# A change to a kernel

A Trainium2 kernel in Tile. Each change is traced through the code before it is run; then its result is given, and at the end why.

## The inputs

From the reference program:

~~~python
D_MODEL = 2048
BATCH = 1
SEQ = 512
DEPTH = 2
N_A_LAYERS = DEPTH // 2
N_B_LAYERS = DEPTH - N_A_LAYERS
SSM_WIDTH = D_MODEL // 2
SSM_GROUP = 16
SSM_GROUPS = SSM_WIDTH // SSM_GROUP
SSM_STATE = 64
DT_MIN = 0.001
DT_MAX = 0.1
N_HEADS = 16
HEAD_DIM = 128
N_KV_HEADS = 4
HEADS_PER_KV = N_HEADS // N_KV_HEADS
ATTN_WIDTH = N_HEADS * HEAD_DIM
KV_WIDTH = N_KV_HEADS * HEAD_DIM
N_BRANCH = 3
CMP_BLOCK = 32
CMP_STRIDE = 16
SEL_BLOCK = 64
N_SELECT = 16
WINDOW = 512
Q_BLOCK = 64
B_IN_WIDTH = ATTN_WIDTH * (1 + N_BRANCH) + N_BRANCH * N_HEADS
LN_EPS = 1e-5
DEEPNORM_ALPHA = (2 * DEPTH) ** 0.25
DEEPNORM_BETA = (8 * DEPTH) ** -0.25
MASK_VALUE = -1e30
FORCE_SCORE = 1e6
kernel_name = "yoco_s5_nsa_deepnorm_trunk"
~~~

The reference program's inputs, by name, type and shape:

~~~text
x: float32 [1, 512, 2048]
a_w_in: float32 [1, 2048, 2048]
a_lam_re: float32 [1, 64, 64]
a_lam_im: float32 [1, 64, 64]
a_log_dt: float32 [1, 64]
a_b_re: float32 [1, 64, 64, 16]
a_b_im: float32 [1, 64, 64, 16]
a_c_re: float32 [1, 64, 16, 64]
a_c_im: float32 [1, 64, 16, 64]
a_d: float32 [1, 1024]
a_w_glu: float32 [1, 1024, 1024]
a_b_glu: float32 [1, 1024]
a_w_out: float32 [1, 1024, 2048]
kv_w: float32 [2048, 3072]
cmp_pos_k: float32 [32, 128]
cmp_w1_k: float32 [4096, 128]
cmp_w2_k: float32 [128, 128]
cmp_pos_v: float32 [32, 128]
cmp_w1_v: float32 [4096, 128]
cmp_w2_v: float32 [128, 128]
b_w_in: float32 [1, 2048, 8240]
b_w_out: float32 [1, 2048, 2048]
ln_g: float32 [2, 2048]
ln_b: float32 [2, 2048]
~~~

## The kernel

This version passes the check below. Parts that the changes do not touch are left out, as marked.

~~~python
import math
from collections import deque
from contextlib import ExitStack
import numpy as np
import concourse.bass as bass
import concourse.tile as tile
from concourse import mybir
from concourse.masks import make_identity
F32 = mybir.dt.float32
F32R = mybir.dt.float32r
I32 = mybir.dt.int32
AF = mybir.ActivationFunctionType
OP = mybir.AluOpType
AX = mybir.AxisListType
PSUM = bass.MemoryType.PSUM
DRAM = bass.MemoryType.DRAM
T = 512
D = 2048
KD = D // 128
E = 1024
KE = E // 128
G = 64
GP = 8
L = 8
NCH = T // L
NH = 16
NKV = 4
ALPHA = 4.0 ** 0.25
LN_EPS = 1e-5
NEG = -1e30
MAGIC = 12582912.0
class Weights:
    RAW, HL = 3, 3
    def __init__(self, nc, pool, units):
        self.nc, self.pool, self.units = nc, pool, units
        self.extra, self.side, self.whole = {}, {}, set()
        self.pool_units = set()
        self.by_dma = set()
        self.raw, self.hl = {}, {}
        self.nd = self.ns = 0
    def _dma(self):
        i = self.nd
        ap = self.units[i]
        t = self.pool.tile([128, 1024], F32, tag="wr", name="wr", bufs=self.RAW)
        n = ap.shape[1]
        self.nc.sync.dma_start(t[:, :n], ap)
        self.raw[i] = t
        self.nd += 1
    def _split(self):
# ... lines 50 to 52 left out
        if i in self.side:
            pool, k = self.side[i]
            t = pool.tile([128, k, 2 * (n // k)], F32R, name="wside")
            h, l = t[:, :, :n // k], t[:, :, n // k:]
            r = r[:, :n].rearrange("p (k m) -> p k m", k=k)
            self.nc.scalar.copy(h, r)
            self.nc.vector.tensor_tensor(l, r, h.bitcast(F32), OP.subtract)
            self.hl[i] = t
            self.ns += 1
            return
        pool, tag, bufs = self.extra.get(i, (self.pool, "", self.HL))
        hl = pool.tile([128, 2, 1024], F32R, tag="hl" + tag, name="hl", bufs=bufs)
        h, l = hl[:, 0], hl[:, 1]
        self.nc.scalar.copy(h[:, :n], r[:, :n])
        if i in self.by_dma:
            self.nc.scalar.mul(l[:, :n], h[:, :n].bitcast(F32), -1.0)
            self.nc.gpsimd.dma_start(l[:, :n], self.units[i], accum_op=OP.add)
        else:
            eng = self.nc.gpsimd if i in self.pool_units else self.nc.vector
            eng.tensor_tensor(l[:, :n], r[:, :n], h[:, :n].bitcast(F32), OP.subtract)
        self.hl[i] = hl if i in self.whole else (h, l)
        self.ns += 1
    def ahead(self, i, loads=RAW - 1):
        i = min(i, len(self.units) - 1)
        while self.ns <= i:
            while self.nd <= min(self.ns + loads, len(self.units) - 1):
                self._dma()
            self._split()
        while self.nd <= min(self.ns + loads, len(self.units) - 1):
            self._dma()
    def get(self, i, ahead=2, loads=RAW - 1):
        self.ahead(i + ahead, loads)
        return self.hl.pop(i)
class Background:
    def __init__(self, lanes, in_turn=False):
        self.order = (lambda i: i) if in_turn else (lambda i: self.ready[i])
        self.lanes = [deque() for _ in range(lanes)]
        self.ready = [0] * lanes
        self.now = 0
    def add(self, lane, gen):
        self.lanes[lane].append(gen)
    def advance(self, lane):
        q, ended = self.lanes[lane], False
        while q:
            try:
                gap = next(q[0])
            except StopIteration:
                q.popleft()
                ended = True
                continue
            if gap is False:
                return ended
            self.ready[lane] = self.now + (GAP if gap is None else gap)
            return True
        return ended
    def step(self):
        for lane in sorted(range(len(self.lanes)), key=self.order):
            if self.advance(lane):
                return True
        return False
    def tick(self, n=3, most=1):
        self.now += n
        for lane in sorted(range(len(self.lanes)), key=self.order):
            if self.ready[lane] <= self.now and self.advance(lane):
                most -= 1
                if not most:
                    return
    def drain(self):
        while self.step():
            pass
        assert not any(self.lanes)
GAP = 18
REST = 21
GS = (12, 24, 24, 24, 24, 21, 24)
GC = (18, 18, 18)
GV = (24, 24, 24, 24, 24, 24)
LANES = (0, 2, 3, 1)
TICK = (3, 1)
def emit(tc, A, out):
    nc = tc.nc
    V, S, P, PE, SP = nc.vector, nc.scalar, nc.gpsimd, nc.tensor, nc.sync
    units, index = [], {}
    def add_units(name, ap, lo=0):
        for i in range(ap.shape[0]):
            index[name, i] = len(units)
            units.append(ap[i])
    units += [A["w_in_a"][0][:, :512], A["w_in_a"][0][:, 512:]] + [A["w_in_a"][i] for i in range(1, 8)]
    for what in L0_TILES:
        index[what] = len(units)
        n = what[1] - 4 if what[0] == "u" else 4 + what[1]
        units += [A["w_in_b"][2 * n], A["w_in_b"][2 * n + 1]]
    add_units("w_glu", A["w_glu"])
    index["w_out"] = len(units)
    units += [A["w_out"][4 * cc + i] for cc, _ in OUT0 for i in range(4)]
    seq = layer1_sequence()
    for what in seq:
        index[what] = len(units)
        if what[0] == "gate":
            units.append(A["w_gate"][0])
        elif what[0] == "cmp":
            units.append(A["cmp_w1"][what[1], what[2]])
        else:
            ap = A["kv_w"] if what[0] == "kv" else A["b_w_in"]
            n = what[1] * NKV + what[2] if what[0] == "kv" else what[1] if what[0] == "q" \
                else NH + what[1] * NH + what[2]
            units += [ap[2 * n], ap[2 * n + 1]]
    index["b_w_out"] = len(units)
    units += [A["b_w_out"][8 * cc + i] for cc, _ in OUT1 for i in range(8)]
    with ExitStack() as top:
        const = top.enter_context(tc.tile_pool(name="const", reuse_waits="tile", bufs=1))
        wp = top.enter_context(tc.tile_pool(name="wp", reuse_waits="tile", bufs=1))
        xp = top.enter_context(tc.tile_pool(name="xp", reuse_waits="tile", bufs=1))
        dram = top.enter_context(tc.tile_pool(name="dram", bufs=1, space=DRAM))
        W = Weights(nc, wp, units)
        W.by_dma.update(range(DMA_FROM, index["w_glu", 0]))
        c = Core(tc, A, W, index, const, xp)
        c.scope, c.dram = top, dram
        sz_d = dram.tile([KE, 128, T], F32, name="sz_d")
        x1_d = dram.tile([4, 128, D], F32, name="x1_d")
        y_d = dram.tile([NH, 128, T], F32, name="y_d")
        with ExitStack() as sc:
            yh, yl, yscope = layer0_in(c, sc, sz_d)
        with yscope, ExitStack() as sc:
            xh, xl = project_out(c, sc, index["w_out"], OUT0, KE, yh, yl, lambda k: None, A["x"], A["ln_g"][0],
                                 A["ln_b"][0], x1_d, True)
        with ExitStack() as sc:
            y = layer1_in(c, sc, seq, xh, xl, y_d)
        with ExitStack() as sc:
            y.pool = sc.enter_context(tc.tile_pool(name="yr", reuse_waits="tile", bufs=5, side="right"))
            project_out(c, sc, index["b_w_out"], OUT1, NH, y.h, y.l, y.prep, x1_d, A["ln_g"][1], A["ln_b"][1], out, False)
class Core:
    def __init__(self, tc, A, W, index, const, xp):
        self.tc, self.nc, self.A, self.W, self.index, self.xp = tc, tc.nc, A, W, index, xp
        self.ident = const.tile([128, 128], F32, name="ident")
        make_identity(self.nc, self.ident)
    def mm3(self, o, sh, sl, mh, ml, start, stop):
        PE = self.nc.tensor
        PE.matmul(o, sh, mh, start=start, stop=False)
        PE.matmul(o, sh, ml, start=False, stop=False)
        PE.matmul(o, sl, mh, start=False, stop=stop)
    def split(self, src, h, l):
        self.nc.scalar.copy(h, src)
        self.nc.vector.tensor_tensor(l, src, h.bitcast(F32), OP.subtract)
def horner(V, out, x, c):
    V.tensor_scalar(out, x, c[-1], None, OP.mult)
    for k in range(len(c) - 2, -1, -1):
        V.scalar_tensor_tensor(out, out, c[k], x, OP.add, OP.mult)
# ... lines 200 to 219 left out
    for _ in range(4):
# ... lines 221 to 250 left out
def paced(gen, gap):
    for _ in gen:
        yield gap
PAD = 16 * (L - 1)
class S5:
    def __init__(self, c, sc, gT, bg):
        tc = c.tc
        self.bg, self.U = bg, {}
        self.u_d = c.dram.tile([8, GP, 16, L, NCH], F32, name="u_d")
        self.y_d = c.dram.tile([8, L, 16, GP, NCH], F32, name="ys_d")
        self.c, self.tc, self.nc, self.A, self.ident, self.gT = c, tc, tc.nc, c.A, c.ident, gT
        self.p1 = sc.enter_context(tc.tile_pool(name="s5p", reuse_waits="tile", bufs=1, side="right"))
        self.tb = sc.enter_context(tc.tile_pool(name="s5t", reuse_waits="tile", bufs=1, side="right"))
        self.ps = sc.enter_context(tc.tile_pool(name="s5ps", reuse_waits="tile", bufs=1, space=PSUM, side="right"))
        self.tab, self.raw, self.rot = {}, {}, {}
        self.summed = self.done = -1
        self.turned = False
        self.banks = False
        self.k_d = c.dram.tile([8, GP, 16, PAD + 128], F32, name="k_d")
        zero = self.tb.tile([64, PAD], F32, tag="ta", name="zero")
        self.nc.gpsimd.memset(zero, 0.0)
        self.nc.gpsimd.dma_start(self.k_d[:, :, :, :PAD].rearrange("t g c n -> (t g) c n"),
                                 zero.unsqueeze(1).to_broadcast([64, 16, PAD]))
    def load(self, ct):
        if ct >= 8 or ct in self.raw:
            return
        raw = self.tb.tile([128, 4, GP, 16], F32, tag="raw", name="raw", bufs=2)
        self.nc.gpsimd.dma_start(raw, self.A["bc"][ct])
        dk = self.tb.tile([16, GP, 16], F32, tag="dk", name="dk", bufs=2)
        self.nc.gpsimd.dma_start(dk, self.A["d"][ct].partition_broadcast(16))
        self.raw[ct] = raw, dk
    def params(self):
        nc, A, p1 = self.nc, self.A, self.p1
        V, S, P, SP = nc.vector, nc.scalar, nc.gpsimd, nc.sync
        scratch = self.tb.tile([128, 18, G], F32, tag="W1", name="scratch", bufs=2)
        pw = self.tb.tile([128, 17 * G], F32, tag="tb", name="pw")
        slot = iter(range(18))
        def new(nm):
            return scratch[:, next(slot)]
        lr, li, ld = new("lr"), new("li"), new("ld")
        for h in range(2):
            P.dma_start(lr[64 * h:64 * h + 64], A["lam_re"])
            P.dma_start(li[64 * h:64 * h + 64], A["lam_im"])
        P.dma_start(ld, A["log_dt"].partition_broadcast(128))
        sg = p1.tile([128, 1], F32, name="sg")
        V.memset(sg[0:64], 1.0)
        V.memset(sg[64:128], -1.0)
        self.sg = sg
        dt, x, mag, th = new("dt"), new("x"), new("mag"), new("th")
        a, b, c, d = new("ta"), new("tb"), new("tc"), new("td")
        e = new("te")
        ni = new("ni").bitcast(I32)
        yield
        yield from exp_f32(V, ld, a, b, c, ni, dt)
        V.tensor_tensor(x, lr, dt, OP.mult)
        V.tensor_tensor(th, li, dt, OP.mult)
        sn, cs = new("sn"), new("cs")
        yield from sincos_f32(V, th, a, b, c, d, e, sn, cs)
# ... lines 309 to 312 left out
        X = pw[:, 512:].rearrange("p (g n) -> p g n", n=9)
        Y = p1.tile([128, G, 9], F32, name="Y")
        Xs = p1.tile([128, G, 9], F32, name="Xs")
# ... lines 316 to 320 left out
        yield
        V.tensor_tensor(a, lr, lr, OP.mult)
        V.tensor_tensor(b, li, li, OP.mult)
        V.tensor_tensor(a, a, b, OP.add)
        inv = x
# ... lines 326 to 328 left out
        cr = p1.tile([128, G], F32, name="cr")
        sci = p1.tile([128, G], F32, name="sci")
        V.tensor_tensor(a, am1, lr, OP.mult)
        V.tensor_tensor(b, ai, li, OP.mult)
        V.tensor_tensor(a, a, b, OP.add)
        V.tensor_tensor(cr, a, inv, OP.mult)
        V.tensor_tensor(a, ai, lr, OP.mult)
        V.tensor_tensor(b, am1, li, OP.mult)
        V.tensor_tensor(a, a, b, OP.subtract)
        V.tensor_tensor(a, a, inv, OP.mult)
# ... lines 339 to 361 left out
        m8 = p1.tile([128, G], F32, name="m8")
# ... lines 363 to 367 left out
    def turns(self, cs, sn, c, u0, u1, u2, u3, d, e):
        P, p1 = self.nc.gpsimd, self.p1
        RB = p1.tile([128, 2, G, 8], F32, name="RB")
        RA = p1.tile([128, 2, G, 4], F32, name="RA")
# ... lines 372 to 398 left out
        t = self.tb.tile([128, 2, G, 8], F32, tag="rt1", name="rtmp")
        def turn(Co, So, C, Sn, cn, sn_, t):
            P.tensor_tensor(t[:, 0], Sn, sn_, OP.mult)
            P.tensor_tensor(t[:, 1], C, sn_, OP.mult)
            P.tensor_tensor(Co, C, cn, OP.mult)
            P.tensor_tensor(Co, Co, t[:, 0], OP.subtract)
            P.tensor_tensor(So, Sn, cn, OP.mult)
            P.tensor_tensor(So, So, t[:, 1], OP.add)
# ... lines 407 to 416 left out
        self.nsb = p1.tile([128, G, 8], F32, name="nsb")
# ... lines 418 to 420 left out
    def rotation(self, ct):
        V, S, tb = self.nc.vector, self.nc.scalar, self.tb
        gs = slice(ct * GP, ct * GP + GP)
        M = NCH // 2
        CS = tb.tile([128, 2, GP, NCH], F32, tag="CS", name="CS")
        t = tb.tile([128, 2, GP, M], F32, tag="rt1", name="rt1")
# ... lines 427 to 429 left out
        late = CS[:, :, :, M:]
# ... lines 431 to 438 left out
    def tables(self, ct):
        nc, tb = self.nc, self.tb
        V, S, P, PE, SP = nc.vector, nc.scalar, nc.gpsimd, nc.tensor, nc.sync
        gs = slice(ct * GP, ct * GP + GP)
        t = {}
        def new(nm, shape, bufs=1, tag=None):
            t[nm] = tb.tile([128] + shape, F32, tag=tag or nm, name=nm, bufs=bufs)
            return t[nm]
# ... lines 447 to 453 left out
        ta, tb_ = new("ta", [GP, 9, 16]), new("tb", [GP, 9, 16])
# ... lines 455 to 464 left out
        kd = tb.tile([16, GP, 16], F32, tag="kd", name="kd")
# ... lines 466 to 483 left out
        kp = tb.tile([16, GP, L, 16], F32, tag="kp", name="kp")
        kps = self.ps.tile([16, GP * 128], F32, tag="y", name="kps")
# ... lines 486 to 503 left out
        for half in range(2):
            qps = self.ps.tile([128, 4, 128], F32, tag="tp", name="qps", bufs=2)
# ... lines 506 to 510 left out
    def bring(self, ct):
        SP = self.nc.sync
        yield 12
        while self.summed < ct - 2:
            yield False
        U = self.tb.tile([128, GP, NCH], F32, tag="U", name="U", bufs=2)
        SP.dma_start(U, self.u_d[ct].rearrange("g c s k -> (c s) g k"))
        self.U[ct] = U
        yield 2
    def land(self, ct):
        yield 12
        self.nc.sync.dma_start(self.gT[:, ct].rearrange("p (s k) -> p s k", s=L),
                                self.y_d[ct].rearrange("s c g k -> (c g) s k"))
        yield 12
        self.done = ct
        yield 2
    def apply(self, ct):
        nc, tb = self.nc, self.tb
        V, S, P, PE, SP = nc.vector, nc.scalar, nc.gpsimd, nc.tensor, nc.sync
        U, t = self.U.pop(ct), self.tab.pop(ct)
        C, Sn = self.rot.pop(ct)
        def turn(o, x, y, op):
            for i in (0, 64):
                V.tensor_tensor(o[i:i + 64], x[i:i + 64], y[64 - i:128 - i], op)
        s1 = self.ps.tile([128, GP, NCH], F32, tag="s1", name="s1", bufs=2)
# ... lines 536 to 539 left out
        e1 = tb.tile([128, GP, NCH], F32, tag="e1", name="e1")
        e2 = tb.tile([128, GP, NCH], F32, tag="e2", name="e2")
        H = tb.tile([128, GP, NCH], F32, tag="H", name="H")
        M8 = tb.tile([128, GP, NCH], F32, tag="M8", name="M8")
# ... lines 544 to 549 left out
        def fl(z):
            return z.rearrange("p g k -> p (g k)")
# ... lines 552 to 556 left out
        V.tensor_tensor(e2[:, :, 1:], H[:, :, :n], Sn[:, :, :n], OP.mult)
        turn(e1[:, :, 1:], e1[:, :, 1:], e2[:, :, 1:], OP.add)
        yield
        ys = self.ps.tile([128, GP, NCH], F32, tag="s1", name="yps", bufs=2)
        for g in range(GP):
            PE.matmul(ys[:, g], t["Tz"][:, g].rearrange("p t c -> p (t c)"), U[:, g], start=True, stop=False)
            PE.matmul(ys[:, g], t["W1"][:, g, 1:9].rearrange("p t c -> p (t c)"), e1[:, g], start=False, stop=True)
            if g % 2 and g < 7:
                yield
        self.summed = ct
        gy = tb.tile([128, GP, NCH], F32, tag="H", name="gy")
# ... lines 568 to 571 left out
    def chain(self):
        yield from paced(self.params(), PACE)
        t, p, r = self.tables(0), self.tables(1), self.rotation(0)
        for what in START:
            if what == "r":
                while not self.turned:
                    yield False
                next(r)
            elif what == "b":
                while not self.banks:
                    yield False
            elif what in "tp":
                next({"t": t, "p": p}[what])
            yield SLOT
        for ct in range(8):
            while ct not in self.U:
                yield False
            a = self.apply(ct)
            r = self.rotation(ct + 1) if ct < 7 else iter(())
            t = p
            p = self.tables(ct + 2) if ct < 6 else iter(())
            for step in CYCLE.split():
                for what in step:
                    next({"a": a, "t": t, "p": p, "r": r}[what], None)
                yield SLOT
XL_DVE = (0, 1, 10, 11, 12, 13, 14, 15)
TPACE = 8
PACE = 9
DMA_FROM = 11
EARLY = 2
ESPLIT = -4
UA = 1
SLOT = 3
START = 'ttttttb....ttttt.rprppp'
CYCLE = 'a a t a t a tt t rt ar a t a p a p ap p'
L0_TILES = [('u', 4), ('z', 0), ('u', 5), ('z', 1), ('u', 6), ('z', 2), ('z', 3), ('u', 7), ('z', 4), ('z', 5), ('z', 6), ('z', 7)]
def layer0_in(c, sc, sz_d):
    tc, nc, A, W, index, mm3, split = c.tc, c.nc, c.A, c.W, c.index, c.mm3, c.split
    V, S, P, PE, SP = nc.vector, nc.scalar, nc.gpsimd, nc.tensor, nc.sync
    xh = c.xp.tile([128, KD, T], F32R, tag="xh", name="xh")
    xl = c.xp.tile([128, KD, T], F32R, tag="xl", name="xl")
    left = ExitStack()
    g_p = left.enter_context(tc.tile_pool(name="gp", reuse_waits="tile", bufs=1))
    gT = g_p.tile([128, KE, T], F32, name="gT")
    pj = left.enter_context(tc.tile_pool(name="pj", reuse_waits="tile", bufs=2, space=PSUM))
    right = ExitStack()
    st = right.enter_context(tc.tile_pool(name="st", reuse_waits="tile", bufs=1, side="right"))
    bg = Background(4)
    s5 = S5(c, right, gT, bg)
    def z_out(n, ps):
        z = st.tile([128, T], F32, tag="z", name="z", bufs=2)
        S.activation(z, ps, AF.Tanh, scale=0.5)
        yield 9
        V.scalar_tensor_tensor(z, z, 1.0, ps, OP.add, OP.mult)
        SP.dma_start(sz_d[n], z)
        yield 1
    def u_out(n, ps):
        S.copy(gT[:, n].rearrange("p (s k) -> p s k", s=L), ps.rearrange("p (k s) -> p s k", s=L)[:, ::-1])
    def u_back(n):
        S.dma_start(s5.u_d[n].rearrange("g c s k -> (g c) (s k)"), gT[:, n])
        bg.add(1, s5.bring(n))
    def by_time(a):
        return a.rearrange("p (s k) -> p k s", s=L)
    def split_g(k):
        split(by_time(gT[:, k]), *(z.rearrange("p (k s) -> p k s", s=L) for z in gs[k]))
    spare = ("z", "z", "U", "U", "e1", "e2", "H")
    xr = {}
    def load_x(k):
        if k < KD:
            i = k % len(spare)
            pool = st if i < 2 else s5.tb
            xr[k] = pool.tile([128, T], F32, tag=spare[i], name="xr", bufs=spare.count(spare[i]))
            SP.dma_start(xr[k], A["xT"][k])
    bg.add(0, s5.chain())
    pss = [pj.tile([128, T], F32, tag="ps", name="ps") for _ in range(2)]
    pss += [s5.ps.tile([128, T], F32, tag="tp", name="ps", bufs=2) for _ in range(2)]
    load_x(0)
    W.ahead(0, 0)
    for k in (1, 2):
        load_x(k)
    for u, ks in enumerate([(0,), (1,)] + [(k, k + 1) for k in range(2, KD, 2)]):
        h, l = W.get(u, 0, 1)
        for k in ks:
            load_x(k + 3)
            x = xr.pop(k)
            S.copy(xh[:, k], x)
            (V if k in XL_DVE else P).tensor_tensor(xl[:, k], x, xh[:, k].bitcast(F32), OP.subtract)
            if k == ks[-1]:
                W.ahead(u + 1)
            for n in range(4):
                lo = 512 * (k - ks[0]) + 128 * n
                ns = slice(lo, lo + 128)
                mm3(pss[n], h[:, ns], l[:, ns], xh[:, k], xl[:, k], k == 0, k == KD - 1)
                bg.tick()
    for n in range(4):
        u_out(n, pss[n])
        if n == UA:
            W.ahead(10)
    for n in range(4):
        u_back(n)
    s5.banks = True
    gs = [tuple(g_p.tile([128, T], F32R, tag=f"g{k}{z}", name="g") for z in "hl") for k in range(EARLY)]
    for what in L0_TILES:
# ... lines 675 to 677 left out
        ps = pj.tile([128, T], F32, tag="ps", name="ps")
        for u in range(2):
            h, l = W.get(index[what] + u, 1)
            for k in range(8):
                if k == 2:
                    W.ahead(index[what] + u + 2)
                kk = 8 * u + k
                ks = slice(k * 128, k * 128 + 128)
                mm3(ps, h[:, ks], l[:, ks], xh[:, kk], xl[:, kk], kk == 0, kk == 15)
                bg.tick(3, 2)
        n = what[1]
# ... lines 689 to 691 left out
        else:
            bg.add(3, z_out(n, ps))
            bg.advance(3)
    gh = c.xp.tile([128, KE, T], F32R, tag="xh", name="gh")
    gl = c.xp.tile([128, KE, T], F32R, tag="xl", name="gl")
    gs += [(gh[:, k], gl[:, k]) for k in range(EARLY, KE)]
    pss, hls = [], []
    for n in range(2):
        pss.append(pj.tile([128, T], F32, tag="ps", name="ps"))
        hls.append(W.get(index["w_glu", n], 1))
    for k in range(KE):
        while s5.done < k:
            bg.step()
        if k >= EARLY:
            split_g(k)
        for n in range(2):
            h, l = hls[n]
            ks = slice(k * 128, k * 128 + 128)
            mm3(pss[n], h[:, ks], l[:, ks], *gs[k], k == 0, k == KE - 1)
        bg.tick(6)
    bg.drain()
    right.close()
    c.first = c.scope.enter_context(tc.tile_pool(name="first", reuse_waits="tile", bufs=1, side="right")).tile([128, 2, T], F32, name="first")
    yscope = ExitStack()
    y_p = yscope.enter_context(tc.tile_pool(name="yp", reuse_waits="tile", bufs=1, side="right"))
    yh = y_p.tile([128, KE, T], F32R, name="yh")
    yl = y_p.tile([128, KE, T], F32R, name="yl")
    gt = left.enter_context(tc.tile_pool(name="gst", reuse_waits="tile", bufs=2))
    bias = gt.tile([128, KE], F32, name="bias", bufs=1)
# ... lines 721 to 723 left out
    def load_z(n):
        if n < KE:
            zs[n] = gt.tile([128, T], F32, tag="z", name="z", bufs=3)
            SP.dma_start(zs[n], sz_d[n])
    load_z(0)
    load_z(1)
    for n in range(KE):
# ... lines 731 to 733 left out
        else:
            h, l = W.get(index["w_glu", n])
            ps = pj.tile([128, T], F32, tag="ps", name="ps")
            for k in range(KE):
                ks = slice(k * 128, k * 128 + 128)
                mm3(ps, h[:, ks], l[:, ks], *gs[k], k == 0, k == KE - 1)
        z = zs.pop(n)
        zk = z.rearrange("p (k s) -> p k s", s=L)
        V.scalar_tensor_tensor(zk, zk, 0.25, by_time(gT[:, n]), OP.mult, OP.mult)
        sig = gt.tile([128, T], F32, tag="sig", name="sig")
        S.activation(sig, ps, AF.Tanh, scale=0.5, bias=bias[:, n:n + 1])
        V.scalar_tensor_tensor(sig, sig, 1.0, z, OP.add, OP.mult)
        split(sig, yh[:, n], yl[:, n])
    left.close()
    return yh, yl, yscope
OUT0 = [(cc, (0, 1, 2, 3)) for cc in range(4)]
OUT1 = [(cc, (0, 1, 2, 3)) for cc in range(4)]
def project_out(c, sc, u0, steps, K, yh, yl, prep, x_res, ln_g, ln_b, x_out, turn):
    tc, nc, W, mm3, split, ident = c.tc, c.nc, c.W, c.mm3, c.split, c.ident
    V, S, P, PE, SP = nc.vector, nc.scalar, nc.gpsimd, nc.tensor, nc.sync
    st = sc.enter_context(tc.tile_pool(name="ost", reuse_waits="tile", bufs=1))
    pj = sc.enter_context(tc.tile_pool(name="opj", reuse_waits="tile", bufs=6, space=PSUM))
    pt = sc.enter_context(tc.tile_pool(name="opt", reuse_waits="tile", bufs=2, space=PSUM))
    n_u = K // 2
    u1 = u0 + len(steps) * n_u
    n_x = n_u - (2 if turn else 3)
    for i in range(n_x):
        W.extra[u1 - n_u + i] = (st, "x", n_x)
        if turn:
            W.extra[u1 + 1 + i] = (st, "x", 2)
    gb = st.tile([128, D], F32, name="gb")
    bb = st.tile([128, D], F32, name="bb")
    P.dma_start(gb, ln_g.partition_broadcast(128))
    P.dma_start(bb, ln_b.partition_broadcast(128))
    v = st.tile([128, 4, D], F32, name="v")
    stats = st.tile([128, 4, 4, 6], F32, name="stats")
    mv = st.tile([128, 4, 2], F32, name="mv")
    rs = st.tile([128, 4, 3], F32, name="rs")
    eps = st.tile([128, 1], F32, name="eps")
    P.memset(eps, LN_EPS)
    if turn:
        W.pool_units.update(u1 + i for i in OPOOL)
    res = {}
    n_res = 3 if turn else 2
    xq = [(cc, t) for cc, ts in steps for t in ts]
    def load_res():
        if xq:
            cc, t = xq.pop(0)
            xr = st.tile([128, 512], F32, tag="xr", name="xr", bufs=n_res)
            SP.dma_start(xr, x_res[t, :, cc * 512:cc * 512 + 512])
            res[cc, t] = xr
    for _ in range(n_res):
        load_res()
    def add(cc, t, ps):
        cs = slice(cc * 512, cc * 512 + 512)
        V.scalar_tensor_tensor(v[:, t, cs], res.pop((cc, t)), ALPHA, ps, OP.mult, OP.add)
        V.bn_stats(stats[:, t, cc], v[:, t, cs])
        load_res()
    if turn:
        xh = c.xp.tile([128, KD, T], F32R, tag="xh", name="x1h")
        xl = c.xp.tile([128, KD, T], F32R, tag="xl", name="x1l")
    turned = [0] * 4
    fg = FG[turn]
    def finish(t):
        V.bn_aggr(mv[:, t], stats[:, t])
        r, q, nb = (rs[:, t, i:i + 1] for i in range(3))
        S.activation(r, mv[:, t, 1:2], AF.Sqrt, bias=eps)
        vs, gs, bs = ([z[:, cc * 512:cc * 512 + 512] for cc in range(4)] for z in (v[:, t], gb, bb))
        how = LN_HOW[turn][t]
        late = []
        early = [cc for cc in range(4) if how[cc] != "p"]
        for i, cc in enumerate(early):
            V.scalar_tensor_tensor(vs[cc], vs[cc], mv[:, t, 0:1], gs[cc], OP.subtract, OP.mult)
            if i % 2:
                yield fg[0]
            if i == (len(early) - 1 if turn else 1):
                V.reciprocal(r, r)
                V.tensor_scalar(q, mv[:, t, 1:2], LN_EPS, r, OP.add, OP.mult)
                V.tensor_scalar(q, q, r, -0.5, OP.mult, OP.mult)
                V.tensor_scalar(r, q, 1.5, r, OP.add, OP.mult)
                if "p" in how:
                    V.tensor_scalar(nb, mv[:, t, 0:1], r, -1.0, OP.mult, OP.mult)
        for cc in sorted(range(4), key=lambda cc: "pmd".index(how[cc])):
            if how[cc] == "d":
                V.scalar_tensor_tensor(vs[cc], vs[cc], r, bs[cc], OP.mult, OP.add)
# ... lines 819 to 841 left out
        for cc in range(4):
            tp = pt.tile([128, 4, 128], F32, name="tp")
            for i in range(4):
                PE.transpose(tp[:, i], vs[cc][:, i * 128:i * 128 + 128], ident)
            h, l = (z[:, 4 * cc:4 * cc + 4, ts] for z in (xh, xl))
            S.copy(h, tp)
            yield fg[3]
            V.tensor_tensor(l, tp, h.bitcast(F32), OP.subtract)
            turned[t] += 1
    bg = Background(4, True)
    def done(cc, t, ps):
        add(cc, t, ps)
        if cc == 3:
            bg.add(t, finish(t))
            bg.advance(t)
    for step, (cc, tiles) in enumerate(steps):
        us = u0 + step * n_u
        ps = {t: pj.tile([128, 512], F32, tag="ps", name="ps") for t in tiles}
        def part(u, t, h, l):
            for k2 in range(2):
                k = 2 * u + k2
                ks = slice(k2 * 512, k2 * 512 + 512)
                ts = slice(t * 128, t * 128 + 128)
                mm3(ps[t], yh[:, k, ts], yl[:, k, ts], h[:, ks], l[:, ks], k == 0, k == K - 1)
                bg.tick(3, 2)
        last = step == len(steps) - 1
        for u in range(0 if last else n_u):
            if step == 0 and u == 2:
                S.activation(rs[:, 0, 0:1], eps, AF.Sqrt)
            if step == 0:
                for k in range(2 * u + 2 if u else 0, min(2 * u + 4, K)):
                    prep(k)
            early = u >= n_u - 3 and step == len(steps) - 2 and not turn
            h, l = W.get(us + u, u - 1 if early else 2)
            for t in tiles:
                part(u, t, h, l)
        if last:
            hl = [W.get(us + i, n_u - 1 - i) for i in range(n_u)]
        for t in tiles:
            for i in range(n_u if last else 0):
                part(i, t, *hl[i])
                if t == 3 and turn:
                    W.ahead(u1 + i)
            done(cc, t, ps[t])
    if not turn:
        bg.drain()
        return
    ps = [pj.tile([128, T], F32, tag="ps", name="ps") for _ in range(2)]
    hl = [W.get(u1 + i, 3 - i) for i in range(4)]
    for half in range(2):
        ts = slice(256 * half, 256 * half + 256)
        while min(turned[2 * half:2 * half + 2]) < 4:
            bg.step()
        for n in range(2):
            for kk in range(KD):
                h, l = hl[2 * n + kk // 8]
                ks = slice(kk % 8 * 128, kk % 8 * 128 + 128)
                mm3(ps[n][:, ts], h[:, ks], l[:, ks], xh[:, kk, ts], xl[:, kk, ts], kk == 0, kk == KD - 1)
                bg.tick(1.5)
    bg.drain()
    for n in range(2):
        S.copy(c.first[:, n], ps[n])
    return xh, xl
POUT = 0
FG = {True: (9, 1, 9, 6), False: (4, 3)}
LN_HOW = {True: ('pddp', 'dppd', 'mdmm', 'dmmm'), False: ('dddd', 'dddd', 'dddd', 'dddd')}
OPOOL = (0, 1, 2, 3)
TWO = 11
YOUT = 1
def layer1_sequence():
    def kv(c, g):
        return ("kv", c, g)
    seq = [kv(0, g) for g in range(NKV)] + [("gate",)]
    for i, w in enumerate([kv(1, 0), kv(1, 1), kv(1, 2), kv(1, 3)]):
        seq += [w, ("cmp", 0, i)]
    for i, w in enumerate([kv(2, 0), kv(3, 0), kv(4, 0), kv(5, 0)]):
        seq += [w, ("cmp", 1, i)]
    seq.append(("q", 0))
    for h in range(NH):
        if (h + 1) % 4 == 0 and h + 1 < NH:
            seq += [kv(c, (h + 1) // 4) for c in range(2, 6)]
        if h + 1 < NH and ("q", h + 1) not in seq:
            seq.append(("q", h + 1))
        if h >= TWO and h + 2 < NH:
            seq.append(("q", h + 2))
        seq += [("z", b, h) for b in range(3)]
    return seq
OFF = {3: 0, 2: 512, 1: 896}
SCORES = (
# ... lines 931 to 938 left out
class Attention:
    def __init__(self, c, sc, y_d):
        tc = c.tc
        self.c, self.tc, self.nc, self.A, self.ident, self.mm3, self.split = c, tc, c.nc, c.A, c.ident, c.mm3, c.split
        self.y_d = y_d
        self.st = sc.enter_context(tc.tile_pool(name="ast", reuse_waits="tile", bufs=1, side="right"))
        self.pp = sc.enter_context(tc.tile_pool(name="aps", reuse_waits="tile", bufs=1, space=PSUM, side="right"))
        nc, st = tc.nc, self.st
        V, P = nc.vector, nc.gpsimd
        self.causal = st.tile([128, 128], F32, name="causal")
        P.memset(self.causal, 0.0)
        P.affine_select(out=self.causal, in_=self.causal, pattern=[[-1, 128]], compare_op=OP.is_ge, fill=NEG,
                        base=0, channel_multiplier=1)
        self.cadd = st.tile([128, 4, 32], F32, name="cadd")
        self.cval = st.tile([128, 4, 32], F32, name="cval")
# ... lines 954 to 957 left out
        self.gate = st.tile([128, 4, 48], F32, name="gate")
# ... lines 959 to 965 left out
    def gates(self, gt):
        yield
        gps = self.pp.tile([128, 4, 96], F32, tag="pt", name="gps", bufs=2)
        for t in range(4):
            self.nc.tensor.transpose(gps[:, t], gt[:, t * 128:t * 128 + 128], self.ident[0:96, 0:96])
        self.nc.vector.tensor_copy(self.gate, gps[:, :, 0:48])
        self.nc.vector.tensor_tensor(self.gate, self.gate, gps[:, :, 48:96], OP.add)
        self.nc.scalar.activation(self.gate, self.gate, AF.Tanh, scale=0.5)
        self.nc.vector.tensor_scalar(self.gate, self.gate, 1.0, 0.25, OP.add, OP.mult)
        yield
    def need(self, cond):
        while not cond():
            yield False
    def kc_tiles(self, c, pool):
        V, S, P, SP = self.nc.vector, self.nc.scalar, self.nc.gpsimd, self.nc.sync
        self.cp = pool
        kh = pool.tile([128, 16, 130], F32R, tag=f"kch{c}", name="kch")
        kl = pool.tile([128, 16, 130], F32R, tag=f"kcl{c}", name="kcl")
        pos = pool.tile([128, 32], F32, tag=f"pos{c}", name="pos")
        P.dma_start(pos, self.A["cmp_pos"][c])
        for i in range(2):
            self.split(pos[:, 16 * i:16 * i + 16], kh[:, :, 129 * i], kl[:, :, 129 * i])
        w2 = pool.tile([128, 128], F32, tag=f"w2{c}", name="w2")
        P.dma_start(w2, self.A["cmp_w2"][c])
        w2h = pool.tile([128, 128], F32R, tag=f"w2h{c}", name="w2h")
        w2l = pool.tile([128, 128], F32R, tag=f"w2l{c}", name="w2l")
        self.split(w2, w2h, w2l)
        self.cw2[c] = w2h, w2l
        self.kc[c] = kh, kl
    def ready(self, what):
        if what[0] == "q":
            return what[1] < 3 or self.scored >= what[1] - 3
        if what[0] == "z":
            return what[2] < 2 or (what[1], what[2] - 2) not in self.z
        return what[1] < 2 or what[2] < 2 or self.past_v.get(what[2] - 2, 0) == 8
    def kc_in(self, c, g, ps):
        kh, kl = self.kc[c]
        self.split(ps.rearrange("p (m r) -> p r m", r=16),
                   *(z[:, :, 1:129].rearrange("p r (m g) -> p r m g", g=NKV)[:, :, :, g] for z in (kh, kl)))
    def compress(self, c, i, W, u):
        PE = self.nc.tensor
        kh, kl = self.kc[c]
        if i == 0:
            self.cps[c] = self.pp.tile([128, 2, 2, 128], F32, tag=f"o{c}", name="cps")
        hl = W.get(u)
# ... lines 1011 to 1021 left out
    def compress_end(self, c):
        V, S, P, PE = self.nc.vector, self.nc.scalar, self.nc.gpsimd, self.nc.tensor
        st, cp, mm3, split = self.st, self.cp, self.mm3, self.split
        o = self.cps.pop(c)
        a = cp.tile([126, 2, 128], F32, tag="ca", name="ca")
# ... lines 1027 to 1029 left out
        ap = self.pp.tile([128, 2, 126], F32, tag="pt", name="cap", bufs=2)
        for half in range(2):
            PE.transpose(ap[:, half], a[:, half], self.ident[0:126, 0:126])
        at = cp.tile([128, 126], F32, tag="cat", name="cat")
        b = cp.tile([128, 1], F32, tag="cb", name="cb")
        t = cp.tile([128, NKV, 32], F32, tag="ct", name="ct")
# ... lines 1036 to 1041 left out
        th = cp.tile([128, NKV, 3, 32], F32R, tag="cth", name="cth")
        tl = cp.tile([128, NKV, 3, 32], F32R, tag="ctl", name="ctl")
# ... lines 1044 to 1048 left out
        p2 = self.pp.tile([128, 4, 128], F32, tag="pt", name="p2", bufs=2)
        if c == 0:
            mm3(p2[:, 0], w2h, w2l, th[:, :, 0], tl[:, :, 0], True, True)
            kc = st.tile([128, NKV, 2, 32], F32R, name="kcmp")
# ... lines 1053 to 1056 left out
        else:
# ... lines 1058 to 1060 left out
            vc = st.tile([96, NKV, 128], F32R, name="vcmp")
            S.copy(vc, p2[0:96])
            V.tensor_tensor(vc[64:96], p2[64:96], vc[64:96].bitcast(F32), OP.subtract)
            self.vcmp = vc
        yield
    def kcmp_in(self, g):
        if self.kcmp is not None:
            for z in range(2):
                self.nc.gpsimd.tensor_copy(self.keys[g][z][:, T:T + 32], self.kcmp[:, g, z])
    def kv_in(self, c, g, ps):
        st, S = self.st, self.nc.scalar
        if c % 2 == 0:
            if g not in self.keys:
                self.keys[g] = [st.tile([128, 2 * T + 32], F32R, tag=f"keys{z}", name="keys", bufs=2) for z in "hl"]
# ... lines 1075 to 1079 left out
                self.split(ps[:, ::-1], *(k[:, :T].rearrange("p (i n) -> p i n", i=4) for k in self.keys[g]))
            self.kv[c, g] = True
            return None
        vt = st.tile([128, T], F32, tag="vt", name="vt", bufs=2)
        S.copy(vt, ps)
        def turn():
            yield
            tp = self.pp.tile([128, 4, 128], F32, tag="pt", name="tp", bufs=2)
            for i in range(4):
                self.nc.tensor.transpose(tp[:, i], vt[:, i * 128:i * 128 + 128], self.ident)
            vh = st.tile([128, 4, 128], F32R, tag=f"vh{c}", name="vh", bufs=2)
            vl = st.tile([128, 4, 128], F32R, tag=f"vl{c}", name="vl", bufs=2)
            self.split(tp, vh, vl)
            self.kv[c, g] = (vh, vl)
            yield
        return turn()
    def q_in(self, h, ps):
        st = self.wk
        qh = st.tile([128, T], F32R, tag="qh", name="qh", bufs=3)
        ql = st.tile([128, T], F32R, tag="ql", name="ql", bufs=3)
        self.nc.scalar.activation(qh, ps, AF.Copy, scale=SCALE)
        self.nc.vector.scalar_tensor_tensor(ql, ps, SCALE, qh.bitcast(F32), OP.mult, OP.subtract)
        self.q[h] = (qh, ql)
    def z_in(self, b, h, ps):
        z = self.wk.tile([128, T], F32, tag=f"z{b}", name="z", bufs=2)
        self.nc.scalar.activation(z, ps, AF.Tanh, scale=0.5)
        self.nc.vector.scalar_tensor_tensor(z, z, 1.0, ps, OP.add, OP.mult)
        self.z[b, h] = z
    def add(self, b, h, o):
        V, P = self.nc.vector, self.nc.gpsimd
        z = self.z.pop((b, h))
        if h not in self.y:
            y = self.wk.tile([128, T], F32, tag="y", name="y", bufs=2)
            self.y[h] = [y, 1]
            V.tensor_tensor(y, o, z, OP.mult)
            return
        y = self.y[h]
        V.tensor_tensor(z, o, z, OP.mult)
        P.tensor_tensor(y[0], y[0], z, OP.add)
        y[1] += 1
        if y[1] == 3:
            (P if YOUT else self.nc.sync).dma_start(self.y_d[h], y[0])
    def room(self, b, h):
        return (b, h) in self.z and self.turn(h)
    def turn(self, h):
        return h < 2 or self.y[h - 2][1] == 3
    def scores(self, h):
        V, S = self.nc.vector, self.nc.scalar
        st, pp = self.wk, self.pp
# ... lines 1129 to 1133 left out
        pc = st.tile([128, 4, 32], F32, tag="pc", name="pc", bufs=2)
        m = st.tile([128, 2, 4], F32, tag="m", name="m", bufs=2)
        for gap, (b, blocks, last) in zip(GS, SCORES):
            yield from self.need(lambda: all(self.past_p[i] >= h - len(b) for i in b))
            for i in b:
                if len(b) > 1:
                    if i == 1:
                        first = st.tile([128, 2, 128], F32, tag="p0", name="p0", bufs=2)
                    self.p[h, i] = {0: first[:, i - 1]}
                    self.sums[h, i] = st.tile([128, 4], F32, tag=f"r{i}", name="r", bufs=2)
                elif 1 not in self.p[h, i]:
                    p = st.tile([128, 1152], F32, tag=f"p{i}", name="p")
                    self.p[h, i].update({j: p[:, OFF[j]:OFF[j] + 128 * (j + 1)] for j in (1, 2, 3)})
            s = pp.tile([128, 512], F32, tag="s", name="s", bufs=2)
# ... lines 1148 to 1173 left out
    def exp(self, h, b, i, s, m):
        self.nc.vector.tensor_reduce(m[:, b - 1, i:i + 1], s, AX.X, OP.max, negate=True)
        self.nc.scalar.activation(self.p[h, b][i], s, AF.Exp, bias=m[:, b - 1, i:i + 1],
                                  accum_out=self.sums[h, b][:, i:i + 1])
    def cmp(self, h):
        V, S, P, PE, SP = self.nc.vector, self.nc.scalar, self.nc.gpsimd, self.nc.tensor, self.nc.sync
        st, pp, mm3, split, ident = self.wk, self.pp, self.mm3, self.split, self.ident
# ... lines 1181 to 1183 left out
        p3 = st.tile([128, 4, 3, 32], F32, tag="p3", name="p3")
        m = st.tile([128, 4], F32, tag="mc", name="mc")
        r = st.tile([128, 4], F32, tag="rc", name="rc")
# ... lines 1187 to 1200 left out
        tp = pp.tile([128, 512], F32, tag="pt", name="tp", bufs=2)
        for i in range(4):
            PE.transpose(tp[0:96, 128 * i:128 * i + 128], p3[:, i].rearrange("p z n -> p (z n)"), ident)
        ph = st.tile([96, 512], F32R, name="pch")
# ... lines 1205 to 1208 left out
        slot = self.outs.pop()
        o = pp.tile([128, T], F32, tag=f"o{slot}", name="o")
# ... lines 1211 to 1214 left out
    def full(self, h, b):
        V, S, P, PE, SP = self.nc.vector, self.nc.scalar, self.nc.gpsimd, self.nc.tensor, self.nc.sync
        st, pp, mm3, split, ident = self.wk, self.pp, self.mm3, self.split, self.ident
# ... lines 1218 to 1229 left out
        for j in range(5):
            if j < 4:
                n = 128 * (4 - j)
                tp = pp.tile([128, 512], F32, tag="pt", name="tp", bufs=2)
# ... lines 1234 to 1236 left out
                ph = st.tile([128, 512], F32R, tag=f"ph{b}", name="ph", bufs=2)
                pl = st.tile([128, 512], F32R, tag=f"pl{b}", name="pl", bufs=2)
                split(tp[:, :n], ph[:, :n], pl[:, :n])
                pts.append((ph, pl, n))
                if j == 3:
                    self.past_p[b] = h
            if j > 0:
                if o is None:
                    yield from self.need(lambda: self.outs and self.turn(h))
                    slot = self.outs.pop()
                    o = pp.tile([128, T], F32, tag=f"o{slot}", name="o")
                ph, pl, n = pts[j - 1]
                mm3(o[:, T - n:], vh[:, j - 1], vl[:, j - 1], ph[:, :n], pl[:, :n], j == 1, j == 4)
            yield GV[1 + j]
        self.past_v[g] = self.past_v.get(g, 0) + 1
        yield from self.need(lambda: self.room(b, h))
        self.add(b, h, o)
        yield REST
        self.outs.append(slot)
SCALE = 128.0 ** -0.5
def layer1_in(c, sc, seq, xh, xl, y_d):
    tc, nc, A, W, index, mm3, split = c.tc, c.nc, c.A, c.W, c.index, c.mm3, c.split
    V, S, P, PE, SP = nc.vector, nc.scalar, nc.gpsimd, nc.tensor, nc.sync
    pj = sc.enter_context(tc.tile_pool(name="pj1", reuse_waits="tile", bufs=2, space=PSUM))
    at = Attention(c, sc, y_d)
    W.ahead(index[seq[2]] + 1)
    bg = Background(4)
    cscope = ExitStack()
    cp = cscope.enter_context(tc.tile_pool(name="cmpp", reuse_waits="tile", bufs=1))
    W.side[index["gate",]] = (cp, KD)
    W.whole.update(index["cmp", i, j] for i in range(2) for j in range(4))
    at.kc_tiles(0, cp)
    for n in range(2):
        at.kc_in(0, n, c.first[:, n])
    for what in seq[2:]:
        u0 = index[what]
        if what[0] == "gate":
            w = W.get(u0)
            ps = pj.tile([128, T], F32, tag="ps", name="ps")
            for k in range(KD):
                if k:
                    PE.matmul(ps[0:48], w[:, k - 1, 0:48], xl[:, k - 1], start=False, stop=False)
                if k == KD - 1:
                    PE.matmul(ps[0:48], w[:, k, 0:48], xl[:, k], start=False, stop=False)
                PE.matmul(ps[0:96], w[:, k], xh[:, k], start=k == 0, stop=k == KD - 1)
            gt = cp.tile([96, T], F32, name="gt")
            S.copy(gt, ps[0:96])
            bg.add(2, at.gates(gt))
            continue
        if what[0] == "cmp":
# ... lines 1287 to 1289 left out
            continue
        if what == seq[-1]:
            y = Heads(c, y_d, at.wk)
        ps = pj.tile([128, T], F32, tag="ps", name="ps")
        for u in range(2):
            h, l = W.get(u0 + u)
            for k in range(8):
                kk = 8 * u + k
                ks = slice(k * 128, k * 128 + 128)
                mm3(ps, h[:, ks], l[:, ks], xh[:, kk], xl[:, kk], kk == 0, kk == 15)
                bg.tick(*TICK)
        if what == ("q", 0):
            bg.drain()
            cscope.close()
            at.wk = sc.enter_context(tc.tile_pool(name="awk", reuse_waits="tile", bufs=1))
        if what == seq[-1]:
            y.begin()
        while not at.ready(what):
            assert bg.step(), what
        if what[0] == "kv" and what[1] < 2:
            if what[2] == 0:
                at.kc_tiles(what[1], cp)
# ... lines 1312 to 1325 left out
class Heads:
    def __init__(self, c, y_d, first):
        self.c, self.y_d, self.first, self.yr, self.pool = c, y_d, first, {}, None
        for k in range(4):
            self.load(k)
    def load(self, k):
        if k < NH:
            self.yr[k] = self.first.tile([128, T], F32, tag=("qh", "ql")[k % 2], name="yr", bufs=3) if k < 4 else \
                self.pool.tile([128, T], F32, tag="yr", name="yr")
            self.c.nc.sync.dma_start(self.yr[k], self.y_d[k])
    def begin(self):
        self.h = self.c.xp.tile([128, NH, T], F32R, tag="xh", name="y1h")
        self.l = self.c.xp.tile([128, NH, T], F32R, tag="xl", name="y1l")
        for k in range(2):
            self.split(k)
    def split(self, k):
        self.c.split(self.yr.pop(k), self.h[:, k], self.l[:, k])
    def prep(self, k):
        self.load(k + 4)
        if k >= 2:
            self.split(k)
def tiles_by_column(w):
    K, N = w.shape
    return np.ascontiguousarray(
        w.reshape(K // 1024, 8, 128, N // 128, 128).transpose(3, 0, 2, 1, 4)).reshape(-1, 128, 1024)
def tiles_by_row(w):
    K, N = w.shape
    return np.ascontiguousarray(
        w.reshape(K // 256, 2, 128, N // 512, 512).transpose(3, 0, 2, 1, 4)).reshape(-1, 128, 1024)
def layout(x, a_w_in, a_lam_re, a_lam_im, a_log_dt, a_b_re, a_b_im, a_c_re, a_c_im, a_d, a_w_glu, a_b_glu, a_w_out,
           kv_w, cmp_pos_k, cmp_w1_k, cmp_w2_k, cmp_pos_v, cmp_w1_v, cmp_w2_v, b_w_in, b_w_out, ln_g, ln_b):
    def both(p, q):
        return np.concatenate([p, q], 0)
# ... lines 1359 to 1387 left out
def build(nc, arrays):
    A = {n: nc.dram_tensor(n, a.shape, mybir.dt.from_np(a.dtype), kind="ExternalInput").ap()
         for n, a in arrays.items()}
    out = nc.dram_tensor("out", (4, 128, D), F32, kind="ExternalOutput").ap()
    with tile.TileContext(nc) as tc:
        with tc.manual_schedule():
            emit(tc, A, out)
def kernel(**inputs):
    import concourse.bacc as bacc
    from concourse.bass_utils import run_bass_kernel_spmd
    arrays = {n: np.ascontiguousarray(a) for n, a in
              layout(**{n: np.asarray(a) for n, a in inputs.items()}).items()}
    nc = bacc.Bacc("TRN2", target_bir_lowering=False, num_devices=1)
    build(nc, arrays)
    r = run_bass_kernel_spmd(nc, [arrays], core_ids=[0])
    return r.results[0]["out"].reshape(1, T, D)
~~~

## The check

Each version is built for the chip and then run in the instruction-level simulator with its race detector on. The run must end, and the outputs must be finite and agree with the reference within bounds. A version can fail by a data race, a semaphore race, a deadlock, NaN or inf, wrong values, a read of memory that it has not written, or a refusal by the build. The simulator fills memory that was never written with NaN and refuses most reads of bytes that still belong to an earlier tile. Tile gives a tile its slot at its first write; tiles of one tag take their slots in the order in which the code first writes them, while other ready work may be reordered; a deadlock over slots is found when the kernel is built. The race detector takes semaphore waits and drains, with what follows from them, as order. Queue order serves between TensorE's matmuls and transposes, except in the row-tile case below; on another engine it does not order a compute instruction's write after an earlier compute instruction's read, whatever the distance. It also counts as data races, when nothing orders them, two engines on one PSUM bank and 32-partition quadrant, reads included; two matmuls from different row tiles of one tiling mode into one bank and quadrant; and two Pool instructions in which different Q7 cores both read or both write the same 16 partitions, the cores being counted from each operand's start partition. A wait on an engine's compute instruction covers its earlier compute instructions. Most reads of SBUF or PSUM bytes last written under another tensor's name are refused, padding included.

## Change 1, to the kernel above

~~~diff
--- before.py
+++ after.py
@@ -60,8 +60,12 @@
             self.hl[i] = t
             self.ns += 1
             return
-        pool, tag, bufs = self.extra.get(i, (self.pool, "", self.HL))
-        hl = pool.tile([128, 2, 1024], F32R, tag="hl" + tag, name="hl", bufs=bufs)
+        extra = self.extra.get(i, (self.pool, "", self.HL))
+        if callable(extra):
+            hl = extra()
+        else:
+            pool, tag, bufs = extra
+            hl = pool.tile([128, 2, 1024], F32R, tag="hl" + tag, name="hl", bufs=bufs)
         h, l = hl[:, 0], hl[:, 1]
         self.nc.scalar.copy(h[:, :n], r[:, :n])
         if i in self.by_dma:
@@ -177,6 +181,7 @@
                                  A["ln_b"][0], x1_d, True)
         with ExitStack() as sc:
             y = layer1_in(c, sc, seq, xh, xl, y_d)
+        c.first_scope.close()
         with ExitStack() as sc:
             y.pool = sc.enter_context(tc.tile_pool(name="yr", reuse_waits="tile", bufs=5, side="right"))
             project_out(c, sc, index["b_w_out"], OUT1, NH, y.h, y.l, y.prep, x1_d, A["ln_g"][1], A["ln_b"][1], out, False)
@@ -711,10 +716,12 @@
         bg.tick(6)
     bg.drain()
     right.close()
-    c.first = c.scope.enter_context(tc.tile_pool(name="first", reuse_waits="tile", bufs=1, side="right")).tile([128, 2, T], F32, name="first")
+    c.first_scope = ExitStack()
+    c.first = c.first_scope.enter_context(tc.tile_pool(name="first", reuse_waits="tile", bufs=1, side="right")).tile([128, FIRST, T], F32, name="first")
     yscope = ExitStack()
     y_p = yscope.enter_context(tc.tile_pool(name="yp", reuse_waits="tile", bufs=1, side="right"))
-    yh = y_p.tile([128, KE, T], F32R, name="yh")
+    c.y_p = y_p
+    yh = y_p.tile([128, KE, T], F32R, tag="yh", name="yh")
     yl = y_p.tile([128, KE, T], F32R, name="yl")
     gt = left.enter_context(tc.tile_pool(name="gst", reuse_waits="tile", bufs=2))
     bias = gt.tile([128, KE], F32, name="bias", bufs=1)
@@ -759,8 +766,16 @@
     n_x = n_u - (2 if turn else 3)
     for i in range(n_x):
         W.extra[u1 - n_u + i] = (st, "x", n_x)
-        if turn:
+    if turn:
+        for i in range(2):
             W.extra[u1 + 1 + i] = (st, "x", 2)
+        late = []
+        def behind_y(i):
+            if not late:
+                late.append(c.y_p.tile([128, KE, T], F32R, tag="yh", name="hly"))
+            return late[0][:, 4 * i:4 * i + 4].rearrange("p k t -> p (k t)").rearrange("p (z n) -> p z n", z=2)
+        for i in range(2):
+            W.extra[u1 + 4 + i] = lambda i=i: behind_y(i)
     gb = st.tile([128, D], F32, name="gb")
     bb = st.tile([128, D], F32, name="bb")
     P.dma_start(gb, ln_g.partition_broadcast(128))
@@ -773,8 +788,9 @@
     P.memset(eps, LN_EPS)
     if turn:
         W.pool_units.update(u1 + i for i in OPOOL)
+        W.by_dma.update(u1 + i for i in (4, 5))
     res = {}
-    n_res = 3 if turn else 2
+    n_res = 2
     xq = [(cc, t) for cc, ts in steps for t in ts]
     def load_res():
         if xq:
@@ -882,27 +898,30 @@
                 part(i, t, *hl[i])
                 if t == 3 and turn:
                     W.ahead(u1 + i)
+            if t == 3 and turn:
+                W.ahead(u1 + 2 * FIRST - 1)
             done(cc, t, ps[t])
     if not turn:
         bg.drain()
         return
-    ps = [pj.tile([128, T], F32, tag="ps", name="ps") for _ in range(2)]
-    hl = [W.get(u1 + i, 3 - i) for i in range(4)]
+    ps = [pj.tile([128, T], F32, tag="ps", name="ps") for _ in range(FIRST)]
+    hl = [W.get(u1 + i, 2 * FIRST - 1 - i) for i in range(2 * FIRST)]
     for half in range(2):
         ts = slice(256 * half, 256 * half + 256)
         while min(turned[2 * half:2 * half + 2]) < 4:
             bg.step()
-        for n in range(2):
+        for n in range(FIRST):
             for kk in range(KD):
                 h, l = hl[2 * n + kk // 8]
                 ks = slice(kk % 8 * 128, kk % 8 * 128 + 128)
                 mm3(ps[n][:, ts], h[:, ks], l[:, ks], xh[:, kk, ts], xl[:, kk, ts], kk == 0, kk == KD - 1)
                 bg.tick(1.5)
     bg.drain()
-    for n in range(2):
+    for n in range(FIRST):
         S.copy(c.first[:, n], ps[n])
     return xh, xl
 POUT = 0
+FIRST = 3
 FG = {True: (9, 1, 9, 6), False: (4, 3)}
 LN_HOW = {True: ('pddp', 'dppd', 'mdmm', 'dmmm'), False: ('dddd', 'dddd', 'dddd', 'dddd')}
 OPOOL = (0, 1, 2, 3)
@@ -1080,7 +1099,7 @@
                 self.split(ps[:, ::-1], *(k[:, :T].rearrange("p (i n) -> p i n", i=4) for k in self.keys[g]))
             self.kv[c, g] = True
             return None
-        vt = st.tile([128, T], F32, tag="vt", name="vt", bufs=2)
+        vt = st.tile([128, T], F32, tag="vt", name="vt", bufs=1)
         S.copy(vt, ps)
         def turn():
             yield
@@ -1259,16 +1278,16 @@
     V, S, P, PE, SP = nc.vector, nc.scalar, nc.gpsimd, nc.tensor, nc.sync
     pj = sc.enter_context(tc.tile_pool(name="pj1", reuse_waits="tile", bufs=2, space=PSUM))
     at = Attention(c, sc, y_d)
-    W.ahead(index[seq[2]] + 1)
+    W.ahead(index[seq[FIRST]] + 1)
     bg = Background(4)
     cscope = ExitStack()
     cp = cscope.enter_context(tc.tile_pool(name="cmpp", reuse_waits="tile", bufs=1))
     W.side[index["gate",]] = (cp, KD)
     W.whole.update(index["cmp", i, j] for i in range(2) for j in range(4))
     at.kc_tiles(0, cp)
-    for n in range(2):
+    for n in range(FIRST):
         at.kc_in(0, n, c.first[:, n])
-    for what in seq[2:]:
+    for what in seq[FIRST:]:
         u0 = index[what]
         if what[0] == "gate":
             w = W.get(u0)
~~~

### Trace

1. The diff, hunk by hunk.
 - `_split`: an `extra` entry may be a callable that supplies `hl`.
 - `emit`: closes `c.first_scope` after `layer1_in`.
 - `layer0_in`: `first` becomes `[128, 3, T]` on its own stack; `yh` gets an explicit tag; `c.y_p` is kept.
 - `project_out`: units u1+4 and u1+5 take halves of a new tile `hly` under tag "yh", and join `by_dma`; `n_res` is 2; an added `W.ahead(u1 + 5)`; three `ps` tiles; three copies into `c.first`.
 - `kv_in`: `vt` goes from 2 slots to 1.
 - `layer1_in`: starts at `seq[3]`, and `kc_in` takes three heads.

2. Unit numbers. K = 8 gives n_u = 4, so u1 = u0 + 16, which is where `w_out` ends. `seq[0:3]` is kv(0,0), kv(0,1), kv(0,2), two units each: u1 to u1+5. `hl[2 * n + kk // 8]` with n up to 2 and kk//8 up to 1 reaches hl[5]. `W.ahead(index[seq[3]] + 1)` is u1+7; gate is u1+8, so `W.side` for the gate is still set before its split. The numbers agree.

3. Old extras. n_x = 2, so the old loop set u1+1 and u1+2 to `(st, "x", 2)`; the new `range(2)` loop sets the same two. Default tag "hl" carries u1-2, u1-1, u1, u1+3 with 3 slots. u1+3 needs u1-2, whose last read is `part(2, 3, ...)`, emitted before `W.ahead(u1 + 3)`. Next users u1+6 and u1+7 replace u1-1 and u1, whose matmuls are all emitted inside `project_out`. No slot is demanded early.

4. Does `hly` demand the slot of `yh` before the last reads of `yh` are emitted? In the t == 3 loop, `W.ahead(u1 + i)` stops at i = 3, so nothing past u1+3 is split. `loads` of 2 brings raw DMAs of u1+4 to u1+6, not splits. `W.ahead(u1 + 2 * FIRST - 1)` comes after the inner loop, when t = 3 has run all four `part` calls and t = 0, 1, 2 are complete. All reads of `yh` therefore precede the first write of `hly`.

5. Can that write still stall in a circle? ScalarE's copy into `hly` waits for the last `mm3` that reads `yh`. Those matmuls need units u1-4 to u1-1, already split, and PSUM slots already granted. Background transposes among them depend on ScalarE, VectorE and GpSimd work emitted earlier. The raw DMA of u1+7 waits for u1+4's copy, and behind it the sync queue holds nothing that the last-step matmuls need: with two residual slots, residual (3,3) is issued by `add(3, 1)`. The chain runs one way.

6. Shape and coverage of `hly`. `late[0][:, 4*i:4*i+4]` is [128, 4, 512], then [128, 2048], then [128, 2, 1024]. i = 0 and i = 1 are disjoint 8 KiB halves of a 16 KiB slot. `S.copy` writes all 1024 of h; `S.mul` writes all of l; the DMA accumulates over them. Matmuls read only `h[:, ks]` and `l[:, ks]`, so every byte is written under the new name. `late` inside `finish` is a local of `finish` and does not touch the closure's list.

7. The accumulating DMA. It is issued by `nc.gpsimd`, with a float32 source and float32r destination; the Trainium skill's DMA page gives both accumulate and cast to SWDGE alone. It adds the DRAM weight to -h, giving w - h. The same page warns that bytes beside an accumulate must wait. The `mul` before it and the matmuls after it are accesses to one tile, which Tile orders. `OPOOL` does not conflict, since it covers u1 to u1+3.

8. PSUM. `opj` has 6 banks and `opt` 2. After 16 step tiles, the three new ones are numbers 16, 17, 18; they take over tiles 10, 11 and 12. Tile 12 is step 3, t = 0, read by `add(3, 0)`, already emitted. `kk == 0` starts at half 1, clearing written bits for the bank but not data (PSUM page); half 0's group has ended by then, so its sums stand. The half-0 columns survive.

9. Space. In `project_out`, `first` grows 2 KiB and `xr` shrinks 2 KiB; `hly` adds none. In `layer1_in`, `first` grows 2 KiB and `vt` shrinks 2 KiB. The final projection loses `first`. No phase exceeds the earlier one, except the end of `layer0_in`: xp 64, wp 36, gp 24, gst about 10, yp 32, first 6, const 0.5, about 173 KiB against roughly 208.

10. Pool order. On the right side `first` opens before `yp`, `yp` closes with `yscope`, and `ast` opens inside `layer1_in` and closes with the `sc` around it. `first_scope.close()` then finds `first` on top. Its last readers are the three `kc_in` calls, long emitted. `yr` over those bytes is written by its own DMA before its split reads.

11. `vt` with one slot: can kv(5, g) write `vt` before the transposes of kv(3, g) are emitted? That would put ScalarE's `S.copy(vt, ps)` behind PE work that itself follows weight splits on ScalarE, a deadlock. `kv_in` returns `turn()`, which yields once and then transposes. Only c = 3 and c = 5 use `vt`. For g = 0, a cmp, kv(4,0) and another cmp stand between. For g = 1 to 3, kv(4, g) and kv(5, g) give 32 ticks of 3, that is 96 units, before the next `kv_in`; `turn` needs one gap of `GAP` = 18 once its lane is free. Between kv(5, g) and kv(3, g+1) lie four heads.

12. Which lane receives `turn`, and what queues before it, is in the left-out lines of `layer1_in`. If it stood behind a `full` waiting in `room` for z(b, 3), it could miss the 96 units, since z(b, 3) follows kv(5, 1). The lane of `scores` has gaps totalling 153, against about 240 units from q(3)'s end to kv(3,1)'s, so that lane could be clear. The printed lines do not show a miss; this remains a possible fault only.

13. `kc_in(0, 2, c.first[:, 2])` reads what `S.copy(c.first[:, 2], ps[2])` wrote, and `seq[3:]` begins at kv(0,3), which fills the last interleaved column of `kh`. All four key heads are written once.

14. Forecast: no fault is established. The riskiest new access is the write of `hly` over `yh`, closed by the placement of `W.ahead(u1 + 2 * FIRST - 1)` after every `part`. The remaining doubt is a slot deadlock on `vt`, whose lane is not printed. The version is expected to pass.

Verdict before the run: it passes the check (chance of passing: 66 in 100).

### Result

The version deadlocked.

~~~text
DeadlockException: Deadlock detected!
Tile hl_2902 (needed by I-2903, InstTensorCopy from kernel.py::70) is waiting for a slot of tag 'hl' (without tag= or offset=, a tile's tag is its name) of pool 'wp' (bufs=3); all of that tag's slots are held by hl_2887, hl_2892, hl_2897.
Tile ps_3079 (needed by I-3088, InstMatmult from kernel.py::195) is waiting for a slot of tag 'ps' (without tag= or offset=, a tile's tag is its name) of pool 'opj' (bufs=6); all of that tag's slots are held by ps_2747, ps_2962, ps_2963, ps_2964, ps_2965, ps_3078.
Tile wr_2905 (needed by I-2906, InstDMACopy from kernel.py::46) is waiting for a slot of tag 'wr' (without tag= or offset=, a tile's tag is its name) of pool 'wp' (bufs=3); all of that tag's slots are held by wr_2890, wr_2895, wr_2900.
If the tiles on a line above must be live at the same time, raise bufs= for their tag or give some of them another tag.
  line 1420, in kernel: build(nc, arrays)
  line 1411, in build: with tile.TileContext(nc) as tc:
~~~

## Why change 1 failed

Another version passed the same check. Against the failing version (the hunks that bear on the fault; 11 others are left out):

~~~diff
--- before.py
+++ after.py
@@ -898,30 +882,27 @@
                 part(i, t, *hl[i])
                 if t == 3 and turn:
                     W.ahead(u1 + i)
-            if t == 3 and turn:
-                W.ahead(u1 + 2 * FIRST - 1)
             done(cc, t, ps[t])
     if not turn:
         bg.drain()
         return
-    ps = [pj.tile([128, T], F32, tag="ps", name="ps") for _ in range(FIRST)]
-    hl = [W.get(u1 + i, 2 * FIRST - 1 - i) for i in range(2 * FIRST)]
+    ps = [pj.tile([128, T], F32, tag="ps", name="ps") for _ in range(2)]
+    hl = [W.get(u1 + i, 3 - i) for i in range(4)]
     for half in range(2):
         ts = slice(256 * half, 256 * half + 256)
         while min(turned[2 * half:2 * half + 2]) < 4:
             bg.step()
-        for n in range(FIRST):
+        for n in range(2):
             for kk in range(KD):
                 h, l = hl[2 * n + kk // 8]
                 ks = slice(kk % 8 * 128, kk % 8 * 128 + 128)
                 mm3(ps[n][:, ts], h[:, ks], l[:, ks], xh[:, kk, ts], xl[:, kk, ts], kk == 0, kk == KD - 1)
                 bg.tick(1.5)
     bg.drain()
-    for n in range(FIRST):
+    for n in range(2):
         S.copy(c.first[:, n], ps[n])
     return xh, xl
 POUT = 0
-FIRST = 3
 FG = {True: (9, 1, 9, 6), False: (4, 3)}
 LN_HOW = {True: ('pddp', 'dppd', 'mdmm', 'dmmm'), False: ('dddd', 'dddd', 'dddd', 'dddd')}
 OPOOL = (0, 1, 2, 3)
@@ -1099,7 +1080,7 @@
                 self.split(ps[:, ::-1], *(k[:, :T].rearrange("p (i n) -> p i n", i=4) for k in self.keys[g]))
             self.kv[c, g] = True
             return None
-        vt = st.tile([128, T], F32, tag="vt", name="vt", bufs=1)
+        vt = st.tile([128, T], F32, tag="vt", name="vt", bufs=2)
         S.copy(vt, ps)
         def turn():
             yield
~~~

`if t == 3 and turn: W.ahead(u1 + 2 * FIRST - 1)` stands inside `for t in tiles:` but outside `for i in range(n_u if last else 0):`, so it runs in every step. In step 0, just before `done(cc, 3, ...)`, it emits the splits of every remaining unit up to u1+5, that is u0+6 to u0+21, ten of them into the default "hl" tag of 3 slots.

The ids fit. ps_2747 is step 0's t=3, ps_2962 to ps_2965 are step 1, and ps_3078 and ps_3079 are step 2's t=0 and t=1. Between ps_2965 and ps_3078 lie 112 ids: 96 matmuls and 16 from `add`, so no weight is split there. Counting five ids a unit, hl_2887, hl_2892, hl_2897 and hl_2902 are likely u0+8 to u0+11.

hl_2902 needs u0+8's slot, so it waits for all of step 2's matmuls on that unit. I-3088, the first for t=1, needs ps_3079. All six "ps" slots are held: five wait for `add` on VectorE. Those adds likely stand behind u0+11's subtract in VectorE's emitted order, and that subtract waits for I-2903. wr_2905 is stuck behind the same split.

The message says only that every slot of the three tags is held; a held slot passes on only after its tile's users. The first hunk shown removes the call, which cures the circle by withdrawing the early prefetch.

On a chip. The build stops while the instructions are being ordered, so no program exists and nothing reaches a chip.

The trace in hindsight. Step 4 went wrong: "`W.ahead(u1 + 2 * FIRST - 1)` comes after the inner loop, when t = 3 has run all four `part` calls". It assumed that the inner loop runs, which holds only for the last step. `range(n_u if last else 0)` is empty in steps 0 to 2, while the `if` below it has no `last` guard. Running step 0 by hand would have shown u0+6 onward split at once: u0+4 and u0+5 are already held by the `W.get(us + u, ...)` calls, and `HL` is 3. Step 4's conclusion falls with it: the call emits the first write of `hly` in step 0, before the reads of `yh` in steps 1 to 3.

Steps 3, 5 and 14 inherit the error: "No slot is demanded early", "The chain runs one way", and the closing by placement. In the passing kernel `W.ahead(u1 + i)` sits inside the inner loop, so the same `t == 3 and turn` test is reached only in the last step.

Step 12's possible fault on `vt` is not what the message names, and no run shows it. The passing version does not have it: the second hunk shown restores `bufs=2`.

To carry over. When a prefetch such as `W.ahead` is added in a nested loop, read its indentation and run the first outer trip: an inner range that is empty until the last step guards only the lines inside it. Then count the units it demands against `bufs` and against the reads emitted so far.
